# Hybrid attention and RWKV layer with merge and gated feed-forward

A Trainium2 kernel in raw Bass, and a series of changes to it. Each change is traced through the code, then its result is given.

The kernel runs one layer over 512 tokens: windowed attention with sinks, a chunked RWKV scan over head pairs, a merge, an output projection, a gated feed-forward block and a final norm. Weight tiles stream through two slots: SyncE loads them, ScalarE copies out a high part, GpSimd subtracts to get a low part, and TensorE sums three products per step into two `dense` PSUM banks. Six further banks, `R[0]` to `R[5]`, are shared in turn by attention, the RWKV products and solve, the merge, and the sums of squares. Each engine has its own program, and counting semaphores such as `g_done`, `g_read`, `lv_done` and `acc_ready` order every hand-over. VectorE and ScalarE evacuate the banks, and SyncE stores the finished `resid` tiles to `out`.

## The inputs

The reference program's inputs, by name, type and shape:

~~~text
x: float32 [1, 512, 2048]
norm_mix: float32 [1, 2048]
norm_ffn: float32 [1, 2048]
norm_final: float32 [2048]
w_in: float32 [1, 2048, 8992]
attn_sinks: float32 [1, 16]
tshift_mix: float32 [1, 3360]
decay_up: float32 [1, 64, 1024]
decay_bias: float32 [1, 1024]
iclr_up: float32 [1, 64, 1024]
iclr_bias: float32 [1, 1024]
gate_up: float32 [1, 160, 1024]
k_k: float32 [1, 1024]
k_a: float32 [1, 1024]
r_k: float32 [1, 16, 64]
lnx_w: float32 [1, 1024]
lnx_b: float32 [1, 1024]
vres_down: float32 [0, 2048, 32]
vres_mix: float32 [0, 32]
vres_up: float32 [0, 32, 1024]
vres_bias: float32 [0, 1024]
w_branch_attn: float32 [1, 1024, 2048]
w_branch_rwkv: float32 [1, 1024, 2048]
w_out: float32 [1, 2048, 2048]
ffn_gate: float32 [1, 2048, 5632]
ffn_up: float32 [1, 2048, 5632]
ffn_down: float32 [1, 5632, 2048]
~~~

## The kernel

This version passes the check below. Parts that the changes do not touch are left out, as marked.

~~~python
import math
from contextlib import ExitStack
import numpy as np
import concourse.bass as bass
from concourse import mybir
P = 128
D_MODEL, T_SEQ = 2048, 512
KD = D_MODEL // P
HEADS, HD = 16, 64
KV_HEADS = 4
GROUP = HEADS // KV_HEADS
WIDTH = HEADS * HD
KV_WIDTH = KV_HEADS * HD
PAIRS = WIDTH // P
BLOCK = 128
NB = T_SEQ // BLOCK
CHUNK = 64
CHUNKS = T_SEQ // CHUNK
LEVELS = 5
HALF = P // 2
LAMBDA = math.exp(-0.5)
DECAY_RANK, ICLR_RANK, GATE_RANK = 64, 64, 160
FFN_HIDDEN = -(-8 * D_MODEL // (3 * 256)) * 256
GROUPS_F = 4
FG = FFN_HIDDEN // P // GROUPS_F
NORM_EPS, LNX_EPS = 1e-5, 64e-5
OUT_PARTS = (1, 1, 2, 4, 4, 4)
assert sum(OUT_PARTS) == KD
SLOT = KD * P
DSLOT = FG * P
STAGES = KV_HEADS // 2
ATT_TILES = 2 + GROUP
LOW0 = STAGES * ATT_TILES
N_LOW = 3
RW0 = LOW0 + N_LOW
RW_TILES = 7
MERGE0 = RW0 + PAIRS * RW_TILES
OUT0 = MERGE0 + KD
FFN0 = OUT0 + KD
FGRP = 2 * FG + KD
C_MUK, C_MUR, C_MUV, C_DB, C_IB, C_KK, C_KA, C_RK, C_LW, C_LB = range(10)
NCST = 10
UNITS = 2 * NB
ATT_FILL = ({"scores": 6, "probs": 4, "out": 2, "first": 0}, {"first": 8, "scores": 2, "probs": 1, "out": 2})
FILL_TILE0 = (ATT_TILES, LOW0, RW0)
for _g in range(STAGES):
    assert UNITS * sum(ATT_FILL[_g].values()) - (UNITS - 1) * ATT_FILL[_g]["first"] == (FILL_TILE0[_g + 1] - FILL_TILE0[_g]) * KD
FILL = {"prep": 2, "tok": 2, "solve": 2, "level_a": 2, "level_b": 1, "rhs": 2, "u": 2, "state": 1,
        "y": 1, "center": 2}
assert (FILL["prep"] + FILL["tok"] + FILL["solve"] + LEVELS * (FILL["level_a"] + FILL["level_b"])
        + CHUNKS * (FILL["rhs"] + FILL["u"] + FILL["state"]) + FILL["y"] + FILL["center"]) == 4 * KD
def index(i, per, off):
    return i * per + off, off % 2, i * (per // 2) + off // 2
def ffn_index(g, i, off):
    off += FFN0
    return g * FGRP + i * 2 + off, off % 2, g * (FGRP // 2) + i + off // 2
class Arena:
    def __init__(self, nc, at):
        self.nc, self.at = nc, at
    def __call__(self, name, shape, dt=mybir.dt.float32):
        size = int(np.prod(shape)) * (1 if dt == mybir.dt.uint8 else 4)
        t = self.nc.alloc_sbuf_tensor_at(name, [P] + list(shape), dt, offset=self.at)
        self.at += -(-size // 32) * 32
        return t
def build_layer(nc, xT, w_slots, w_ups, w_gu, w_down, norms, pair_cst, low_mu,
                sinks, consts, scan_lq, level_masks, att_cst, out):
    f32, f32r, u8 = mybir.dt.float32, mybir.dt.float32r, mybir.dt.uint8
    ALU, ACT = mybir.AluOpType, mybir.ActivationFunctionType
    AX = mybir.AxisListType.X
    MUL, ADD, SUB = ALU.mult, ALU.add, ALU.subtract
    V, A, PE = nc.vector, nc.scalar, nc.tensor
    gates_dram = nc.dram_tensor("gates_dram", (4 * PAIRS, P, T_SEQ), f32, kind="Internal").ap()
    y_dram = nc.dram_tensor("y_dram", (2 * PAIRS, P, T_SEQ), f32, kind="Internal").ap()
    x2_dram = nc.dram_tensor("x2_dram", (KD, P, T_SEQ), f32, kind="Internal").ap()
# ... lines 75 to 91 left out
    X = start("X", [KD, T_SEQ])
# ... lines 93 to 126 left out
    Y = rw("Y", [2, NB, P])
# ... lines 128 to 132 left out
    S, SA = rw("S", [P]), rw("SA", [P])
# ... lines 134 to 146 left out
    ffn = Arena(nc, keep.at)
    resid = ffn("resid", [KD, T_SEQ])
    G_hi = ffn("G_hi", [FG, T_SEQ], f32r)
    gate_n, gate_s, hid = (ffn(n, [T_SEQ]) for n in ("gate_n", "gate_s", "hid"))
    merged_end = keep.at + 2 * KD * T_SEQ * 4
    fend = Arena(nc, merged_end + T_SEQ * 4)
    G_lo = fend("G_lo", [FG, T_SEQ], f32r)
    facc, fsq = fend("facc", [T_SEQ]), fend("fsq", [T_SEQ])
    assert ffn.at <= merged_end
    assert max(rw.at, att.at, early.at, late.at, fend.at) <= nc.sbuf_usable_end
    with ExitStack() as ctx:
        def sem(name):
            return ctx.enter_context(nc.semaphore(name))
        dense = [ctx.enter_context(nc.psum_tensor(f"dense{i}", [P, T_SEQ], f32)) for i in range(2)]
        R = [ctx.enter_context(nc.psum_tensor(f"work{i}", [P, T_SEQ], f32)) for i in range(6)]
        RA, RB = (R[3], R[5]), (R[4], R[0])
        RL = (R[2], R[0])
        raw_loaded = [sem(f"raw_loaded{s}") for s in range(2)]
        hi_ready, lo_ready = sem("hi_ready"), sem("lo_ready")
        tile_done = sem("tile_done")
        evacuated = sem("evacuated")
        cst_loaded, att_loaded, rw_loaded = sem("cst_loaded"), sem("att_loaded"), sem("rw_loaded")
        norms_loaded = sem("norms_loaded")
        x_loaded = [sem(f"x_loaded{g}") for g in range(KD // 2)]
        sq_ready, ss_done = sem("sq_ready"), sem("ss_done")
        sq_used = [sem("sq_used_even"), sem("sq_used_odd")]
        ms_ready, rms_ready = sem("ms_ready"), sem("rms_ready")
        h_hi_ready, h_lo_ready = sem("h_hi_ready"), sem("h_lo_ready")
        low_ready, shifted = sem("low_ready"), sem("shifted")
        zeroed = sem("zeroed")
        vt_done, vtok_ready = sem("vt_done"), sem("vtok_ready")
        scores_done, stats_ready, exp_done = sem("scores_done"), sem("stats_ready"), sem("exp_done")
# ... lines 179 to 186 left out
        prep_ready, bonus_done, bonus_read = sem("prep_ready"), sem("bonus_done"), sem("bonus_read")
        tok_done, tok_read, g_done, g_read = (
            sem("tok_done"), sem("tok_read"), sem("g_done"), sem("g_read"))
        l_read = sem("l_read")
        ln_done, ln_read, lv_done, lv_read = (
            sem("ln_done"), sem("ln_read"), sem("lv_done"), sem("lv_read"))
# ... lines 193 to 221 left out
        def g_bank(w):
            return ((R[3], R[4]), (R[5], R[0]))[w % 2][w // 2 % 2]
        def by_block(ap):
            return ap.rearrange("p (t n) -> p t n", t=NB)
        def R_half(bank):
            return bank[:, 0:NB * HALF].rearrange("p (t n) -> p t n", t=NB)
        def second_halves(ap, level):
            dims = "p t" if len(ap.shape) == 3 else "p"
            split = ap.rearrange(f"{dims} (g two n) -> {dims} g two n", two=2, n=2 << level)
            return split[:, :, :, 1, :] if len(ap.shape) == 3 else split[:, :, 1, :]
        def wide(ap, n):
            return ap.unsqueeze(1).to_broadcast([P, n, ap.shape[-1]])
        def tile_of(buf, m):
            return buf[:, m, :] if isinstance(m, int) else buf[:, bass.ds(m, 1), :].rearrange(
                "p a n -> p (a n)")
        class Fill:
            def __init__(self, step, counts=FILL):
                self.pos, self.step, self.counts = 0, step, counts
            def __call__(self, place):
                for _ in range(self.counts[place]):
                    self.step(self.pos // KD, self.pos % KD)
                    self.pos += 1
        block = ctx.enter_context(nc.Block())
        @block.sync
        def _(sp):
            def load(ix, src=None, cols=SLOT):
                n, s, _ = ix
                src = w_slots[n] if src is None else src
                if not (isinstance(n, int) and n < 2):
                    sp.wait_ge(lo_ready, n - 1)
                sp.dma_start(raw[s][:, 0:cols], src).then_inc(raw_loaded[s], 16)
# ... lines 253 to 270 left out
            sp.dma_start(cp_all[:], pair_cst).then_inc(rw_loaded, 16)
            def load_pair(i, u, store=True):
                p = i * 2 + u
                sp.wait_ge(ups_done, p + 1)
                sp.dma_start(ups[u % 2][:], w_ups[p]).then_inc(ups_loaded[u % 2], 16)
                for j in range(RW_TILES):
                    load(index(i, 2 * RW_TILES, RW0 + 2 + u * RW_TILES + j))
                    if j == 0 and store:
                        sp.wait_ge(y_fin, p)
                        sp.dma_start(y_dram[p + PAIRS - 1], bonus[:]).then_inc(y_stored, 16)
# ... lines 281 to 318 left out
            def load_down(g):
                with sp.Fori(0, KD // 2) as i:
                    for u in range(2):
                        load(ffn_index(g, i, 2 * FG + u), w_down[g * KD + i * 2 + u], DSLOT)
            for t in range(1, 5):
                for u in range(2):
                    load(ffn_index(0, t, u), w_gu[t * 2 + u])
                if t == 1:
                    sp.wait_ge(tile_done, FFN0)
                m = slice(4 * (t - 1), 4 * t)
                sp.dma_start(resid[:, m, :], x2_dram[m].rearrange("k p t -> p k t")
                             ).then_inc(resid_loaded, 16)
            with sp.Fori(5, FG) as t:
                for u in range(2):
                    load(ffn_index(0, t, u), w_gu[t * 2 + u])
            load_down(0)
            with sp.Fori(1, GROUPS_F) as g:
                with sp.Fori(0, FG) as t:
                    for u in range(2):
                        load(ffn_index(g, t, u), w_gu[g * (2 * FG) + t * 2 + u])
                load_down(g)
            m = 0
            for count in OUT_PARTS:
                sp.wait_ge(out_ready, m + count)
                sp.dma_start(out[m:m + count].rearrange("k p t -> p k t"), resid[:, m:m + count, :]
                             ).then_inc(out_stored, 16)
                m += count
            sp.wait_ge(out_stored, 16 * len(OUT_PARTS))
        @block.gpsimd
        def _(pool):
            def low_part(ix, cols=SLOT):
                n, s, _ = ix
                pool.wait_ge(hi_ready, n + 1)
                nc.gpsimd.tensor_tensor(wlo[s][:, 0:cols], raw[s][:, 0:cols],
                                        whi[s][:, 0:cols].bitcast(f32), SUB).then_inc(lo_ready, 1)
            pool.wait_ge(lo_ready, 1)
            low_part(index(0, 2, 1))
            nc.gpsimd.memset(sqsum[1][:], 0.0)
            for k in range(1, KD, 2):
                pool.wait_ge(sq_ready, k + 1)
                nc.gpsimd.drain()
                nc.gpsimd.tensor_tensor(sqsum[1][:], sqsum[1][:], sq[k % 4][:], ADD
                                        ).then_inc(sq_used[1], 1)
            low_part(index(0, 2, 2))
            with pool.Fori(1, MERGE0 // 2) as i:
                for u in range(2):
                    low_part(index(i, 2, 1 + u))
            assert MERGE0 % 2
            low_part(index(0, 2, MERGE0))
            low_part(index(0, 2, MERGE0 + 1))
            for k in range(PAIRS):
                pool.wait_ge(yb_hi, k + 1)
                nc.gpsimd.tensor_tensor(H_lo[:, k, :], ystage[:, k, :], H_hi[:, k, :].bitcast(f32), SUB
                                        ).then_inc(attn_lo, 1)
            with pool.Fori(1, (FFN0 - MERGE0) // 2) as i:
                for u in range(2):
                    low_part(index(i, 2, MERGE0 + u))
            with pool.Fori(0, GROUPS_F) as g:
                with pool.Fori(0, FG) as t:
                    for u in range(2):
                        low_part(ffn_index(g, t, u))
                with pool.Fori(0, KD // 2) as i:
                    for u in range(2):
                        low_part(ffn_index(g, i, 2 * FG + u), DSLOT)
        @block.scalar
        def _(act):
# ... lines 385 to 389 left out
            for s in range(2):
                act.sem_inc(gate_stored[s], 16)
                act.sem_inc(x2_stored[s], 16)
            def copy(dst, src, scale=1.0):
                return A.activation(dst, src, ACT.Copy, scale=scale)
            def split(ix, cols=SLOT):
                n, s, h = ix
                act.wait_ge(raw_loaded[s], h * 16 + 16)
                if not (isinstance(n, int) and n < 2):
                    act.wait_ge(tile_done, n - 1)
                copy(whi[s][:, 0:cols], raw[s][:, 0:cols]).then_inc(hi_ready, 1)
            act.wait_ge(norms_loaded, 16)
            def hi_part(k):
                act.wait_ge(x_loaded[k // 2], 16)
                copy(H_hi[:, k, :], X[:, k, :], norm_g[:, 0, k:k + 1]).then_inc(h_hi_ready, 1)
            def square(k):
                if k >= 4:
                    act.wait_ge(sq_used[k % 2], k // 2 - 1)
                A.activation(sq[k % 4][:], X[:, k, :], ACT.Square).then_inc(sq_ready, 1)
# ... lines 409 to 417 left out
            act.wait_ge(tile_done, 1)
            copy(kT[0][:, BLOCK:BLOCK + T_SEQ], dense[0][:]).then_inc(evacuated, 1)
            split(index(0, 2, 2))
            act.wait_ge(tile_done, 2)
            copy(vT[0][:], dense[1][:]).then_inc(evacuated, 1)
            act.wait_ge(ms_ready, 1)
            A.activation(rstd1[:], rstd1[:], ACT.Sqrt).then_inc(rms_ready, 1)
            for n in range(1, ATT_TILES):
                split(index(0, 2, n + 2))
            for g in range(STAGES):
                def next_tile(tile, k):
                    if k == KD - 1:
                        split(index(0, 2, FILL_TILE0[g] + tile + 2))
                fill = Fill(next_tile, ATT_FILL[g])
                def exps(w):
                    act.wait_ge(stats_ready, g * UNITS + w + 1)
                    for h in range(GROUP):
                        A.activation(probs[w % 2][:, h, :], probs[w % 2][:, h, :], ACT.Exp,
                                     bias=negmax[w % 2][:, h:h + 1],
                                     accum_out=rowsum[w % 2][:, h:h + 1])
                    A.activation(sinkexp[w % 2][:], sinkexp[w % 2][:], ACT.Exp).then_inc(exp_done, 1)
                act.wait_ge(vt_done, g + 1)
                act.wait_ge(zeroed, 2)
                copy(vtok[g][:, 1:NB + 1, :], by_block(R[0][:])).then_inc(vtok_ready, 1)
                exps(0)
                fill("first")
                for w in range(UNITS):
                    e, b = w // NB, w % NB
                    W = g * UNITS + w
# ... lines 447 to 449 left out
                    copy(pT[:, 0, :], R[5][:])
                    copy(pT[:, 1, :], R[0][:]).then_inc(pt_read, 1)
                    if w + 1 < UNITS:
                        exps(w + 1)
# ... lines 454 to 467 left out
            with act.Fori(0, PAIRS // 2) as i:
                for u in range(2):
                    p = i * 2 + u
                    c = cp[u]
                    def front_tile(j):
                        split(index(i, 2 * RW_TILES, RW0 + u * RW_TILES + j + 2))
# ... lines 474 to 490 left out
                    A.activation(icl[:], R[1][:], ACT.Sigmoid, bias=c[:, C_IB:C_IB + 1]
                                 ).then_inc(up_read, 1)
                    copy(gbuf[:], R[2][:]).then_inc(up_read, 1)
                    act.wait_ge(cum_ready, p + 1)
                    A.activation(a_in[:], csum[:], ACT.Exp, scale=-LAMBDA)
                    A.activation(zq[:, :, 0, :], zq[:, :, 0, :], ACT.Exp, scale=-LAMBDA)
                    A.activation(grow[:], csum[:], ACT.Exp, scale=LAMBDA).then_inc(exps_ready, 1)
                    front_tile(1)
                    act.wait_ge(kn_read, p + 1)
                    A.activation(tmp1[:], tmp1[:], ACT.Sqrt).then_inc(kn_root, 1)
                    front_tile(2)
                    fill("prep")
                    for bank, dst, count in ((R[1], btok, 1), (R[2], ktok, 2), (R[0], vtk, 3)):
                        act.wait_ge(tok_done, p * 3 + count)
                        copy(dst[:], by_block(bank[:])).then_inc(tok_read, 1)
                    fill("tok")
                    for w in range(2 * NB):
                        act.wait_ge(g_read, p * (2 * NB) + w + 1)
                        copy(Xi[:, w % 2, w // 2, :], g_bank(w)[:, 0:P]).then_inc(l_read, 1)
                    fill("solve")
                    for e in range(2):
                        act.wait_ge(ln_done, p * 2 + e + 1)
                        copy(Ln[:, e], by_block(RL[e][:])).then_inc(ln_read, 1)
                    act.wait_ge(lv_done, p + 1)
                    copy(lv[:], by_block(R[1][:])).then_inc(lv_read, 1)
                    for level in range(LEVELS):
                        for e in range(2):
                            act.wait_ge(x_done, p * (2 * LEVELS) + 2 * level + e + 1)
                            copy(Xi[:, e], by_block(RA[e][:])).then_inc(x_read, 1)
                            act.wait_ge(w1_done, p * (2 * LEVELS) + 2 * level + e + 1)
                            copy(W1[:, e], R_half(RB[e])).then_inc(w1_read, 1)
                        fill("level_a")
                        fill("level_b")
                    for n in range(CHUNKS):
                        t, lo = n // 2, CHUNK * (n % 2)
                        if n + 1 < CHUNKS:
                            end = n * CHUNK + CHUNK - 1
                            act.wait_ge(s_ready, p * CHUNKS + n + 1)
                            copy(SA[:], S[:], a_in[:, end:end + 1]).then_inc(sa_ready, 1)
                        act.wait_ge(m2_done, p * CHUNKS + n + 1)
                        copy(utok[lo:lo + CHUNK, t, :], R[3][lo:lo + CHUNK, 0:P]).then_inc(u_ready, 1)
                        if n:
                            fill("u")
# ... lines 534 to 537 left out
                    act.wait_ge(y_done, p + 1)
                    copy(csum[:], R[5][:]).then_inc(y_ready, 1)
                    fill("y")
                    act.wait_ge(cen_done, p + 1)
                    copy(kkbuf[:], R[0][:])
                    A.activation(tmp1[:], R[0][:], ACT.Square).then_inc(cen_read, 1)
                    fill("center")
# ... lines 545 to 547 left out
            for k in range(KD - 1):
                act.wait_ge(ystage_loaded[k // 2], 16)
                copy(H_hi[:, k, :], ystage[:, k, :]).then_inc(yb_hi, 1)
            act.wait_ge(y_fin, PAIRS)
            copy(H_hi[:, KD - 1, :], bonus[:]).then_inc(yb_hi, 1)
            with act.Fori(0, KD // 2) as i:
                for u in range(2):
                    m = i * 2 + u
                    split(index(i, 2, MERGE0 + u + 2))
                    act.wait_ge(mrg_ready, m + 1)
                    copy(tile_of(M_hi, m), mrg[u][:]).then_inc(m_hi_ready, 1)
            with act.Fori(0, KD // 2) as i:
                for u in range(2):
# ... lines 561 to 563 left out
                    act.dma_start(x2_dram[m], x2[u][:]).then_inc(x2_stored[u], 16)
                    act.wait_ge(acc_ready, m + 1)
                    A.activation(sqx[:], x2[u][:], ACT.Square).then_inc(x2sq_ready, 1)
                    copy(tile_of(H_hi, m), x2[u][:], norm_g[:, 1, bass.ds(m, 1)]).then_inc(x2_hi, 1)
            act.wait_ge(ms2_ready, 1)
            A.activation(rstd[:], rstd[:], ACT.Sqrt).then_inc(rms2_ready, 1)
            def hidden(g, t, cols):
                for u in range(2):
                    if u == 1:
                        hn = g * FG + t
                        act.wait_ge(gate_n_ready, hn + 1)
                        A.activation(gate_s[:], gate_n[:], ACT.Silu).then_inc(silu_ready, 1)
                    split(ffn_index(g, t, u + 2), cols)
                    if u == 1:
                        act.wait_ge(hid_ready, hn + 1)
                        copy(tile_of(G_hi, t), hid[:]).then_inc(g_hi_ready, 1)
            def last_square(m):
                act.wait_ge(fin_ready, m + 1)
                act.wait_ge(acc_ready, m + KD + 1)
                A.activation(fsq[:], tile_of(resid, m), ACT.Square).then_inc(fsq_ready, 1)
            def hidden_tiles(g):
                with act.Fori(0, FG - 1) as t:
                    hidden(g, t, SLOT)
                hidden(g, FG - 1, DSLOT)
# ... lines 588 to 604 left out
        def _(dve):
# ... lines 606 to 608 left out
            def fence():
                V.drain()
            V.memset(proj[:, 0:1], 0.0)
            V.drain().then_inc(zeroed, 1)
            dve.wait_ge(norms_loaded, 16)
            V.memset(sqsum[0][:], 0.0)
# ... lines 615 to 629 left out
            for g in range(STAGES):
                V.memset(kT[g][:, 0:BLOCK], 0.0)
                V.memset(vtok[g][:, 0, :], 0.0)
            V.drain().then_inc(zeroed, 1)
            dve.wait_ge(rms_ready, 1)
            V.reciprocal(rstd1[:], rstd1[:])
# ... lines 636 to 639 left out
            def evacuate(dst, n, s):
                dve.wait_ge(tile_done, n + 1)
                V.tensor_tensor(dst, rstd1[:], dense[s][:], MUL).then_inc(evacuated, 1)
            def evacuate_qkv(g, j):
                n = g * ATT_TILES + j
                if j == 0:
                    evacuate(kT[g][:, BLOCK:BLOCK + T_SEQ], n, n % 2)
                elif j == 1:
                    evacuate(vT[g][:], n, n % 2)
                else:
                    dve.wait_ge(tile_done, n + 1)
                    V.scalar_tensor_tensor(qT[g][:, j - 2, :], dense[n % 2][:], HD ** -0.5, rstd1[:],
                                           MUL, MUL).then_inc(evacuated, 1)
            def shift(dst, mu, scratch=tmp1):
                fence()
                cur, prev = proj[:, 1:T_SEQ + 1], proj[:, 0:T_SEQ]
                V.tensor_tensor(scratch[:], prev, cur, SUB)
                fence()
                V.scalar_tensor_tensor(dst, scratch[:], mu, cur, MUL, ADD).then_inc(shifted, 1)
# ... lines 659 to 661 left out
            for g in range(STAGES):
                def next_tile(tile, k):
                    if k < KD - 1:
                        return
                    if g + 1 < STAGES:
                        evacuate_qkv(g + 1, tile)
                    else:
                        evacuate(proj[:, 1:T_SEQ + 1], LOW0 + tile, tile % 2)
                        shift(low[tile][:], lowmu[:, tile:tile + 1])
                fill = Fill(next_tile, ATT_FILL[g])
                def stats(w):
                    e, b = w // NB, w % NB
                    W = g * UNITS + w
# ... lines 675 to 716 left out
            with dve.Fori(0, PAIRS // 2) as i:
                for u in range(2):
# ... lines 719 to 723 left out
                    def gate_step(tile, k):
                        if k < KD - 1:
                            return
                        dve.wait_ge(gate_stored[tile % 2], (p * 2 + tile // 2) * 16 + 16)
                        evacuate(gout[tile % 2][:], n0 + 3 + tile, (s0 + 3 + tile) % 2)
                    fill = Fill(gate_step)
                    zn, q = zq[:, :, 0, :], zq[:, :, 1, :]
                    V.tensor_copy(c[:], tile_of(cp_all, p))
                    V.drain().then_inc(cp_ready, 1)
                    evacuate(proj[:, 1:T_SEQ + 1], n0, s0)
                    shift(kbuf[:], col(C_MUK))
# ... lines 735 to 740 left out
                    fence()
                    V.tensor_tensor(zn, by_block(csum[:]), by_block(grow[:]), SUB).then_inc(cum_ready, 1)
                    V.tensor_scalar(tmp2[:], icl[:], 1.0, col(C_KA), SUB, MUL)
                    fence()
# ... lines 745 to 773 left out
                    for t in range(NB):
                        for e in range(2):
                            bank = g_bank(2 * t + e)
                            dve.wait_ge(g_done, p * (2 * NB) + 2 * t + e + 1)
                            V.tensor_tensor(lq[:, e, t].rearrange("p a b -> p (a b)"),
                                            bank[:, P:4 * P], lq_mask, MUL)
                            V.copy_predicated(Y[:, e, t, :], masks[:, 0:P], bank[:, 0:P]
                                              ).then_inc(g_read, 1)
                    fill("solve")
                    for level in range(LEVELS):
# ... lines 784 to 795 left out
                    for n in range(CHUNKS):
                        t, lo = n // 2, CHUNK * (n % 2)
                        dve.wait_ge(m1_done, p * CHUNKS + n + 1)
                        if n == 0:
                            dve.wait_ge(lv_read, p + 1)
                        V.tensor_tensor(rhs[lo:lo + CHUNK, t, :], lv[lo:lo + CHUNK, t, :],
                                        R[2][lo:lo + CHUNK, 0:P], ADD).then_inc(rhs_ready, 1)
# ... lines 803 to 848 left out
            with dve.Fori(0, KD // 2) as i:
                for u in range(2):
# ... lines 851 to 855 left out
                    V.tensor_tensor(x2[u][:], xin[u][:], bank[:], ADD).then_inc(bank_read, 1)
                    V.drain().then_inc(x2_ready, 1)
                    dve.wait_ge(x2sq_ready, m + 1)
                    V.tensor_tensor(sqacc[:], sqacc[:], sqx[:], ADD).then_inc(acc_ready, 1)
                    dve.wait_ge(x2_hi, m + 1)
                    V.scalar_tensor_tensor(tile_of(H_lo, m), x2[u][:], norm_g[:, 1, bass.ds(m, 1)],
                                           tile_of(H_hi, m).bitcast(f32), MUL, SUB
                                           ).then_inc(x2_lo, 1)
            dve.wait_ge(ss2_done, 1)
            V.tensor_scalar(rstd[:], R[2][:], 1.0 / D_MODEL, NORM_EPS, MUL, ADD).then_inc(ms2_ready, 1)
            dve.wait_ge(rms2_ready, 1)
            V.reciprocal(rstd[:], rstd[:])
            fence()
            def hidden_tiles(g):
                with dve.Fori(0, FG) as t:
                    n, s, _ = ffn_index(g, t, 0)
                    hn = g * FG + t
                    dve.wait_ge(tile_done, n + 1)
                    V.tensor_tensor(gate_n[:], rstd[:], dense[s][:], MUL).then_inc(bank_read, 1)
                    V.drain().then_inc(gate_n_ready, 1)
                    dve.wait_ge(tile_done, n + 2)
                    V.tensor_tensor(hid[:], rstd[:], dense[1 - s][:], MUL).then_inc(bank_read, 1)
                    fence()
                    dve.wait_ge(silu_ready, hn + 1)
                    V.tensor_tensor(hid[:], hid[:], gate_s[:], MUL).then_inc(hid_ready, 1)
                    dve.wait_ge(g_hi_ready, hn + 1)
                    V.tensor_tensor(tile_of(G_lo, t), hid[:], tile_of(G_hi, t).bitcast(f32), SUB
                                    ).then_inc(g_lo_ready, 1)
            def down_tile(g, i, u):
                n, s, _ = ffn_index(g, i, 2 * FG + u)
                m = i * 2 + u
                dve.wait_ge(tile_done, n + 1)
                V.tensor_tensor(tile_of(resid, m), tile_of(resid, m), dense[s][:], ADD
                                ).then_inc(bank_read, 1)
            with dve.Fori(0, GROUPS_F - 1) as g:
                hidden_tiles(g)
                dve.wait_ge(resid_loaded, 64)
                with dve.Fori(0, KD // 2) as i:
                    for u in range(2):
                        down_tile(g, i, u)
            hidden_tiles(GROUPS_F - 1)
            V.memset(facc[:], 0.0)
            fence()
            def last_down(i, u, add=True):
                down_tile(GROUPS_F - 1, i, u)
                V.drain().then_inc(fin_ready, 1)
                if add:
                    dve.wait_ge(fsq_ready, i * 2 + u + 1)
                    V.tensor_tensor(facc[:], facc[:], fsq[:], ADD).then_inc(acc_ready, 1)
            with dve.Fori(0, KD // 2 - 1) as i:
                for u in range(2):
                    last_down(i, u)
            last_down(KD // 2 - 1, 0)
            last_down(KD // 2 - 1, 1, False)
            dve.wait_ge(ss2_done, 2)
            V.tensor_scalar(rstd[:], R[2][:], 1.0 / D_MODEL, NORM_EPS, MUL, ADD).then_inc(ms2_ready, 1)
            dve.wait_ge(rms2_ready, 2)
            V.reciprocal(rstd[:], rstd[:])
            fence()
            for m in range(KD):
                V.scalar_tensor_tensor(resid[:, m, :], resid[:, m, :], norm_g[:, 2, m:m + 1], rstd[:],
                                       MUL, MUL).then_inc(out_ready, 1)
        @block.tensor
        def _(pe):
            pe.sem_inc(pt_done, 2)
            pe.sem_inc(pv_done, 1)
            pe.sem_inc(ups_done, 2)
            def steps(s, bank, ks, first, last, hi=H_hi, lo=H_lo, w0=0):
                for k in ks:
                    wk = slice((k - w0) * P, (k - w0 + 1) * P)
                    PE.matmul(bank[:], whi[s][:, wk], hi[:, k, :], start=(k == first), stop=False)
                    PE.matmul(bank[:], whi[s][:, wk], lo[:, k, :], start=False, stop=False)
                    done = PE.matmul(bank[:], wlo[s][:, wk], hi[:, k, :], start=False, stop=(k == last))
                return done
            def front_tile(ix):
                n, s, _ = ix
                pe.wait_ge(lo_ready, n + 1)
                pe.wait_ge(evacuated, n + 1)
                steps(s, dense[s], range(KD), 0, KD - 1).then_inc(tile_done, 1)
# ... lines 935 to 954 left out
            for g in range(STAGES):
                def next_tile(tile, k):
                    n, s, _ = index(0, 2, FILL_TILE0[g] + tile)
                    if k == 0:
                        pe.wait_ge(lo_ready, n + 1)
                        pe.wait_ge(evacuated, n + 1)
                    done = steps(s, dense[s], [k], 0, KD - 1)
                    if k == KD - 1:
                        done.then_inc(tile_done, 1)
                fill = Fill(next_tile, ATT_FILL[g])
                def scores(w):
                    e, b = w // NB, w % NB
                    pe.wait_ge(pv_read, g * UNITS + w + 1)
                    rows = slice(e * HD, e * HD + HD)
                    for h in range(GROUP):
                        done = PE.matmul(
                            R[1 + 2 * (w % 2) + h // 2][:, (h % 2) * 2 * BLOCK:(h % 2 + 1) * 2 * BLOCK],
                            qT[g][rows, h, b * BLOCK:(b + 1) * BLOCK],
                            kT[g][rows, b * BLOCK:(b + 2) * BLOCK], start=True, stop=True)
                    done.then_inc(scores_done, 1)
# ... lines 975 to 981 left out
                for w in range(UNITS):
                    e, b = w // NB, w % NB
                    W = g * UNITS + w
# ... lines 985 to 1005 left out
            with pe.Fori(0, PAIRS // 2) as i:
                for u in range(2):
                    p = i * 2 + u
                    heads = [slice(e * HD, e * HD + HD) for e in range(2)]
                    def tile_ix(j):
                        return index(i, 2 * RW_TILES, RW0 + u * RW_TILES + j)
                    def gate_step(tile, k):
                        n, s, _ = tile_ix(3 + tile)
                        if k == 0:
                            pe.wait_ge(lo_ready, n + 1)
                            pe.wait_ge(evacuated, n + 1)
                        done = steps(s, dense[s], [k], 0, KD - 1)
                        if k == KD - 1:
                            done.then_inc(tile_done, 1)
# ... lines 1020 to 1027 left out
                    PE.matmul(R[0][:], up[0:64, 0, :], low[0][0:64, :], start=True, stop=True)
                    PE.matmul(R[1][:], up[64:128, 0, :], low[0][64:128, :], start=True, stop=True)
                    PE.matmul(R[2][:], up[:, 1, :], low[1][:], start=True, stop=False)
                    rest = GATE_RANK - P
                    PE.matmul(R[2][:], up[0:rest, 2, :], low[2][0:rest, :], start=False, stop=True
                              ).then_inc(ups_done, 1)
                    front_tile(tile_ix(1))
                    pe.wait_ge(ksq_ready, p + 1)
                    PE.matmul(R[3][:], head_ones, tmp1[:], start=True, stop=True).then_inc(kn_done, 1)
                    front_tile(tile_ix(2))
                    fill("prep")
                    pe.wait_ge(prep_ready, p + 1)
                    PE.matmul(R[3][:], head_ones, tmp2[:], start=True, stop=True).then_inc(bonus_done, 1)
                    for bank, src in ((R[1], icl), (R[2], kap), (R[0], vbuf)):
                        if src is vbuf:
                            pe.wait_ge(shifted, p * 3 + N_LOW + 3)
                        for t in range(NB):
                            done = PE.transpose(bank[:, t * P:(t + 1) * P], src[:, t * P:(t + 1) * P],
                                                ident)
                        done.then_inc(tok_done, 1)
                    fill("tok")
                    pe.wait_ge(bonus_read, p + 1)
                    pe.wait_ge(tok_read, p * 3 + 3)
                    for t in range(NB):
                        for e in range(2):
                            w = 2 * t + e
                            bank = g_bank(w)
                            if w >= 4:
                                pe.wait_ge(l_read, p * (2 * NB) + w - 3)
                            tok = slice(t * P, (t + 1) * P)
                            both = zq[heads[e], t].rearrange("p a n -> p (a n)")
                            PE.matmul(bank[:, 0:2 * P], icl[heads[e], tok], both, start=True, stop=True)
                            PE.matmul(bank[:, 2 * P:4 * P], kap[heads[e], tok], both,
                                      start=True, stop=True).then_inc(g_done, 1)
                    fill("solve")
                    pe.wait_ge(g_read, (p + 1) * (2 * NB))
                    for t in range(NB):
                        for e in range(2):
                            done = PE.matmul(R[1][:, t * P + e * HD:t * P + e * HD + HD],
                                             lq[:, e, t, 1, :], vtk[:, t, heads[e]],
                                             start=True, stop=True)
                    done.then_inc(lv_done, 1)
                    pe.wait_ge(l_read, (p + 1) * (2 * NB))
                    for e in range(2):
                        for t in range(NB):
                            done = PE.transpose(RL[e][:, t * P:(t + 1) * P], Xi[:, e, t, :], ident)
                        done.then_inc(ln_done, 1)
                    for level in range(LEVELS):
                        done_l = p * (2 * LEVELS) + 2 * level
                        for e in range(2):
                            if level:
                                pe.wait_ge(p2_read, done_l - 2 + e + 1)
                            for t in range(NB):
                                done = PE.transpose(RA[e][:, t * P:(t + 1) * P], Y[:, e, t, :], ident)
                            done.then_inc(x_done, 1)
                            if not level:
                                pe.wait_ge(ln_read, p * 2 + e + 1)
                            for t in range(NB):
                                if level < LEVELS - 1:
                                    done = PE.matmul(RB[e][:, t * HALF:(t + 1) * HALF], Ln[:, e, t, :],
                                                     second_halves(Y[:, e, t, :], level),
                                                     start=True, stop=True)
                                    continue
                                for lo in (0, CHUNK):
                                    mid, c0 = lo + CHUNK // 2, t * HALF + lo // 2
                                    done = PE.matmul(RB[e][lo:mid, c0:c0 + CHUNK // 2],
                                                     Ln[:, e, t, lo:mid],
                                                     Y[:, e, t, mid:lo + CHUNK], start=True, stop=True)
                            done.then_inc(w1_done, 1)
                        fill("level_a")
# ... lines 1098 to 1114 left out
                    for n in range(CHUNKS):
# ... lines 1116 to 1130 left out
                        if n + 1 < CHUNKS:
                            PE.matmul(R[4][:, 0:P], btok[here, t, :], utok[here, t, :],
                                      start=True, stop=False)
                            PE.matmul(R[4][:, 0:P], ktok[here, t, :], vtk[here, t, :],
                                      start=False, stop=True).then_inc(m3_done, 1)
                        if n % 2:
                            for e in range(2):
# ... lines 1138 to 1146 left out
                    pe.wait_ge(y_ready, p + 1)
                    PE.matmul(R[0][:], head_center, csum[:], start=True, stop=True).then_inc(cen_done, 1)
                    fill("center")
                    pe.wait_ge(cen_read, p + 2)
                    PE.matmul(R[1][:], head_mean, tmp1[:], start=True, stop=True).then_inc(var_done, 1)
            pe.wait_ge(evacuated, MERGE0 + 2)
            pe.wait_ge(cen_read, PAIRS + 1)
# ... lines 1154 to 1157 left out
            def merge_steps(u, half, ks):
                lo_done, flag = ((attn_lo, attn_half), (rwkv_lo, tile_done))[half]
                for k in ks:
                    pe.wait_ge(lo_done, k + 1)
                    done = steps((MERGE0 + u) % 2, halves[u][half], [half * PAIRS + k],
                                 half * PAIRS, half * PAIRS + PAIRS - 1)
                    if k == PAIRS - 1:
                        done.then_inc(flag, 1)
# ... lines 1166 to 1178 left out
            def later_tile(ix, ks=KD, hi=H_hi, lo=H_lo):
                n, s, _ = ix
                pe.wait_ge(lo_ready, n + 1)
                pe.wait_ge(bank_read, n - OUT0 + 1)
                steps(s, dense[s], range(ks), 0, ks - 1, hi, lo).then_inc(tile_done, 1)
            def tile_as_ready(ix, ready, count, depth=KD, hi=H_hi, lo=H_lo):
                n, s, _ = ix
                pe.wait_ge(lo_ready, n + 1)
                pe.wait_ge(bank_read, n - OUT0 + 1)
                pe.wait_ge(ready, count - 1)
                steps(s, dense[s], range(depth - 1), 0, depth - 1, hi, lo)
                pe.wait_ge(ready, count)
                steps(s, dense[s], [depth - 1], 0, depth - 1, hi, lo).then_inc(tile_done, 1)
            tile_as_ready(index(0, 2, OUT0), m_lo_ready, KD, KD, M_hi, M_lo)
# ... lines 1193 to 1196 left out
            def down_tiles(g):
                tile_as_ready(ffn_index(g, 0, 2 * FG), g_lo_ready, g * FG + FG, FG, G_hi, G_lo)
                later_tile(ffn_index(g, 0, 2 * FG + 1), FG, G_hi, G_lo)
                with pe.Fori(1, KD // 2) as i:
                    for u in range(2):
                        later_tile(ffn_index(g, i, 2 * FG + u), FG, G_hi, G_lo)
            tile_as_ready(ffn_index(0, 0, 0), x2_lo, KD)
            PE.matmul(R[2][:], ones, sqacc[:], start=True, stop=True).then_inc(ss2_done, 1)
            later_tile(ffn_index(0, 0, 1))
            with pe.Fori(1, FG) as t:
                for u in range(2):
                    later_tile(ffn_index(0, t, u))
            down_tiles(0)
            with pe.Fori(1, GROUPS_F) as g:
                with pe.Fori(0, FG) as t:
                    for u in range(2):
                        later_tile(ffn_index(g, t, u))
                down_tiles(g)
            pe.wait_ge(acc_ready, 2 * KD)
            PE.matmul(R[2][:], ones, facc[:], start=True, stop=False)
            pe.wait_ge(fsq_ready, KD)
            PE.matmul(R[2][:], ones, fsq[:], start=False, stop=True).then_inc(ss2_done, 1)
def _tiles(w):
    k, n = w.shape
    return np.ascontiguousarray(w.reshape(k // P, P, n // P, P).transpose(2, 1, 0, 3)).reshape(n // P, P, k)
def _shape_constants():
    i = np.arange(P)
    eye = np.eye(P, dtype=np.float32)
    head = (i[:, None] // HD == i[None, :] // HD).astype(np.float32)
    consts = np.stack([eye, np.ones((P, P), np.float32), head, head / HD, eye - head / HD], 1)
    s, t = i[:, None], i[None, :]
    same = s // CHUNK == t // CHUNK
    lq_mask = np.stack([same & (t >= s), same & (t > s), same & (t >= s)], 1).astype(np.float32)
    scan = np.broadcast_to((np.arange(T_SEQ) % CHUNK != 0).astype(np.float32), (P, T_SEQ))
    scan_lq = np.concatenate([scan, lq_mask.reshape(P, 3 * P)], 1)
    levels = []
    for l in range(LEVELS + 1):
# ... lines 1234 to 1245 left out
def kernel(**inputs):
# ... lines 1247 to 1295 left out
    args = {n: nc.dram_tensor(n, v.shape, mybir.dt.from_np(v.dtype), kind="ExternalInput").ap()
            for n, v in arrays.items()}
    out = nc.dram_tensor("out", (KD, P, T_SEQ), mybir.dt.float32, kind="ExternalOutput").ap()
# ... lines 1299 to 1302 left out
~~~

## The check

Each version is built for the chip and then run in the instruction-level simulator with its race detector on. The run must end, and the outputs must be finite and agree with the reference within bounds. A version can fail by a data race (a PSUM bank conflict among them), a semaphore race, a deadlock, NaN or inf, wrong values, a read of memory that it has not written, or a refusal by the build. The simulator fills memory that was never written with NaN and refuses most reads of bytes that still belong to an earlier tile.

## Change 1, to the kernel above

~~~diff
--- before.py
+++ after.py
@@ -24,8 +24,6 @@
 GROUPS_F = 4
 FG = FFN_HIDDEN // P // GROUPS_F
 NORM_EPS, LNX_EPS = 1e-5, 64e-5
-OUT_PARTS = (1, 1, 2, 4, 4, 4)
-assert sum(OUT_PARTS) == KD
 SLOT = KD * P
 DSLOT = FG * P
 STAGES = KV_HEADS // 2
@@ -160,7 +158,6 @@
         dense = [ctx.enter_context(nc.psum_tensor(f"dense{i}", [P, T_SEQ], f32)) for i in range(2)]
         R = [ctx.enter_context(nc.psum_tensor(f"work{i}", [P, T_SEQ], f32)) for i in range(6)]
         RA, RB = (R[3], R[5]), (R[4], R[0])
-        RL = (R[2], R[0])
         raw_loaded = [sem(f"raw_loaded{s}") for s in range(2)]
         hi_ready, lo_ready = sem("hi_ready"), sem("lo_ready")
         tile_done = sem("tile_done")
@@ -337,13 +334,11 @@
                     for u in range(2):
                         load(ffn_index(g, t, u), w_gu[g * (2 * FG) + t * 2 + u])
                 load_down(g)
-            m = 0
-            for count in OUT_PARTS:
-                sp.wait_ge(out_ready, m + count)
-                sp.dma_start(out[m:m + count].rearrange("k p t -> p k t"), resid[:, m:m + count, :]
-                             ).then_inc(out_stored, 16)
-                m += count
-            sp.wait_ge(out_stored, 16 * len(OUT_PARTS))
+            for g in range(4):
+                sp.wait_ge(out_ready, 4 * g + 4)
+                sp.dma_start(out[4 * g:4 * g + 4].rearrange("k p t -> p k t"),
+                             resid[:, 4 * g:4 * g + 4, :]).then_inc(out_stored, 16)
+            sp.wait_ge(out_stored, 64)
         @block.gpsimd
         def _(pool):
             def low_part(ix, cols=SLOT):
@@ -505,14 +500,14 @@
                         copy(dst[:], by_block(bank[:])).then_inc(tok_read, 1)
                     fill("tok")
                     for w in range(2 * NB):
-                        act.wait_ge(g_read, p * (2 * NB) + w + 1)
+                        act.wait_ge(g_done, p * (2 * NB) + w + 1)
                         copy(Xi[:, w % 2, w // 2, :], g_bank(w)[:, 0:P]).then_inc(l_read, 1)
                     fill("solve")
                     for e in range(2):
                         act.wait_ge(ln_done, p * 2 + e + 1)
-                        copy(Ln[:, e], by_block(RL[e][:])).then_inc(ln_read, 1)
+                        copy(Ln[:, e], by_block(R[1 + e][:])).then_inc(ln_read, 1)
                     act.wait_ge(lv_done, p + 1)
-                    copy(lv[:], by_block(R[1][:])).then_inc(lv_read, 1)
+                    copy(lv[:], by_block(R[3][:])).then_inc(lv_read, 1)
                     for level in range(LEVELS):
                         for e in range(2):
                             act.wait_ge(x_done, p * (2 * LEVELS) + 2 * level + e + 1)
@@ -896,17 +891,13 @@
             hidden_tiles(GROUPS_F - 1)
             V.memset(facc[:], 0.0)
             fence()
-            def last_down(i, u, add=True):
-                down_tile(GROUPS_F - 1, i, u)
-                V.drain().then_inc(fin_ready, 1)
-                if add:
-                    dve.wait_ge(fsq_ready, i * 2 + u + 1)
+            with dve.Fori(0, KD // 2) as i:
+                for u in range(2):
+                    m = i * 2 + u
+                    down_tile(GROUPS_F - 1, i, u)
+                    V.drain().then_inc(fin_ready, 1)
+                    dve.wait_ge(fsq_ready, m + 1)
                     V.tensor_tensor(facc[:], facc[:], fsq[:], ADD).then_inc(acc_ready, 1)
-            with dve.Fori(0, KD // 2 - 1) as i:
-                for u in range(2):
-                    last_down(i, u)
-            last_down(KD // 2 - 1, 0)
-            last_down(KD // 2 - 1, 1, False)
             dve.wait_ge(ss2_done, 2)
             V.tensor_scalar(rstd[:], R[2][:], 1.0 / D_MODEL, NORM_EPS, MUL, ADD).then_inc(ms2_ready, 1)
             dve.wait_ge(rms2_ready, 2)
@@ -1053,6 +1044,7 @@
                             w = 2 * t + e
                             bank = g_bank(w)
                             if w >= 4:
+                                pe.wait_ge(g_read, p * (2 * NB) + w - 3)
                                 pe.wait_ge(l_read, p * (2 * NB) + w - 3)
                             tok = slice(t * P, (t + 1) * P)
                             both = zq[heads[e], t].rearrange("p a n -> p (a n)")
@@ -1061,17 +1053,17 @@
                                       start=True, stop=True).then_inc(g_done, 1)
                     fill("solve")
                     pe.wait_ge(g_read, (p + 1) * (2 * NB))
+                    pe.wait_ge(l_read, (p + 1) * (2 * NB))
+                    for e in range(2):
+                        for t in range(NB):
+                            done = PE.transpose(R[1 + e][:, t * P:(t + 1) * P], Xi[:, e, t, :], ident)
+                        done.then_inc(ln_done, 1)
                     for t in range(NB):
                         for e in range(2):
-                            done = PE.matmul(R[1][:, t * P + e * HD:t * P + e * HD + HD],
+                            done = PE.matmul(R[3][:, t * P + e * HD:t * P + e * HD + HD],
                                              lq[:, e, t, 1, :], vtk[:, t, heads[e]],
                                              start=True, stop=True)
                     done.then_inc(lv_done, 1)
-                    pe.wait_ge(l_read, (p + 1) * (2 * NB))
-                    for e in range(2):
-                        for t in range(NB):
-                            done = PE.transpose(RL[e][:, t * P:(t + 1) * P], Xi[:, e, t, :], ident)
-                        done.then_inc(ln_done, 1)
                     for level in range(LEVELS):
                         done_l = p * (2 * LEVELS) + 2 * level
                         for e in range(2):
@@ -1212,10 +1204,8 @@
                     for u in range(2):
                         later_tile(ffn_index(g, t, u))
                 down_tiles(g)
-            pe.wait_ge(acc_ready, 2 * KD)
-            PE.matmul(R[2][:], ones, facc[:], start=True, stop=False)
-            pe.wait_ge(fsq_ready, KD)
-            PE.matmul(R[2][:], ones, fsq[:], start=False, stop=True).then_inc(ss2_done, 1)
+            pe.wait_ge(acc_ready, 2 * KD + 1)
+            PE.matmul(R[2][:], ones, facc[:], start=True, stop=True).then_inc(ss2_done, 1)
 def _tiles(w):
     k, n = w.shape
     return np.ascontiguousarray(w.reshape(k // P, P, n // P, P).transpose(2, 1, 0, 3)).reshape(n // P, P, k)
~~~

The change stores `out` in four equal parts, adds the last square into `facc`, moves the `Ln` transposes to `R[1]` and `R[2]` and the `lv` product to `R[3]`, and starts the `Xi` copies on `g_done`. Two things are to be checked: whether the `lv` copy from `R[3]` finishes before `RA[0]` is written, and whether ScalarE and VectorE may both read a `g_bank` after `g_done`.

TensorE puts the `lv` product in `R[3]`, raises `lv_done`, and enters level 0. There `if level:` skips the `p2_read` wait, so the next writes are four transposes of `Y[:, 0, t, :]` into `RA[0]`, which is `R[3]` again. ScalarE copies `R[3]` into `lv` behind two `Ln` copies, and TensorE passes no wait on `lv_read` between the product and those transposes. Reader and writer are unordered here, but late in the pair.

Earlier in the pair, `g_bank(0)` is also `R[3]`. Its second matmul raises `g_done` to `p * 8 + 1`. VectorE waits for that count, reads columns 128 to 511 with `tensor_tensor` and 0 to 127 with `copy_predicated`, then raises `g_read`. ScalarE now waits for the same `g_done` count and copies columns 0 to 127 into `Xi`.

The added `g_read` wait holds back TensorE, not ScalarE. The Trainium skill's page "PSUM — Partial Sum Buffer" counts two engines reading one bank and quadrant together as a collision. At `w = 0` the two reads race in `R[3]`, before the `lv` product exists.

Verdict: it fails with a data race.

Result: the version failed with a data race.

~~~text
PsumBankConflict: PSUM bank conflict (core 0): Activation READ(work3) and the earlier DVE READ(work3) both use PSUM bank 5, partitions 0-31, and nothing orders them: the earlier instruction is DVE instruction #310 and engine Activation is only synchronized with DVE instructions through #308. Two engines may not access one 2048-byte PSUM bank within the same 32-partition quadrant at the same time, reads included and whether or not their bytes overlap (here partitions 0-127 on DVE and 0-127 on Activation): the bank is one single-ported RAM per partition and the hardware does not arbitrate. On trn2 the NEFF runs to completion and NRT reports TRAINIUM_NC_ERROR_TYPE_PSUM_COLLISION (NRT_EXEC_COMPLETED_WITH_ERR, code 1004), a colliding read can return corrupted data and a colliding Activation or DVE write is mostly dropped; measured for every pairing of a PE write, an Activation read or write and a DVE read or write in one block, clean across quadrants and across banks. Order the two with a semaphore wait, or put them on different banks. (neuron-cc's scheduler fences such pairs, in a pass concourse does not run; Tile serializes the accesses to each PSUM bank.)
[cut]
~~~

## Change 2, to the kernel above

~~~diff
--- before.py
+++ after.py
@@ -24,8 +24,6 @@
 GROUPS_F = 4
 FG = FFN_HIDDEN // P // GROUPS_F
 NORM_EPS, LNX_EPS = 1e-5, 64e-5
-OUT_PARTS = (1, 1, 2, 4, 4, 4)
-assert sum(OUT_PARTS) == KD
 SLOT = KD * P
 DSLOT = FG * P
 STAGES = KV_HEADS // 2
@@ -337,13 +335,11 @@
                     for u in range(2):
                         load(ffn_index(g, t, u), w_gu[g * (2 * FG) + t * 2 + u])
                 load_down(g)
-            m = 0
-            for count in OUT_PARTS:
-                sp.wait_ge(out_ready, m + count)
-                sp.dma_start(out[m:m + count].rearrange("k p t -> p k t"), resid[:, m:m + count, :]
-                             ).then_inc(out_stored, 16)
-                m += count
-            sp.wait_ge(out_stored, 16 * len(OUT_PARTS))
+            for g in range(4):
+                sp.wait_ge(out_ready, 4 * g + 4)
+                sp.dma_start(out[4 * g:4 * g + 4].rearrange("k p t -> p k t"),
+                             resid[:, 4 * g:4 * g + 4, :]).then_inc(out_stored, 16)
+            sp.wait_ge(out_stored, 64)
         @block.gpsimd
         def _(pool):
             def low_part(ix, cols=SLOT):
@@ -896,17 +892,13 @@
             hidden_tiles(GROUPS_F - 1)
             V.memset(facc[:], 0.0)
             fence()
-            def last_down(i, u, add=True):
-                down_tile(GROUPS_F - 1, i, u)
-                V.drain().then_inc(fin_ready, 1)
-                if add:
-                    dve.wait_ge(fsq_ready, i * 2 + u + 1)
+            with dve.Fori(0, KD // 2) as i:
+                for u in range(2):
+                    m = i * 2 + u
+                    down_tile(GROUPS_F - 1, i, u)
+                    V.drain().then_inc(fin_ready, 1)
+                    dve.wait_ge(fsq_ready, m + 1)
                     V.tensor_tensor(facc[:], facc[:], fsq[:], ADD).then_inc(acc_ready, 1)
-            with dve.Fori(0, KD // 2 - 1) as i:
-                for u in range(2):
-                    last_down(i, u)
-            last_down(KD // 2 - 1, 0)
-            last_down(KD // 2 - 1, 1, False)
             dve.wait_ge(ss2_done, 2)
             V.tensor_scalar(rstd[:], R[2][:], 1.0 / D_MODEL, NORM_EPS, MUL, ADD).then_inc(ms2_ready, 1)
             dve.wait_ge(rms2_ready, 2)
@@ -1061,9 +1053,14 @@
                                       start=True, stop=True).then_inc(g_done, 1)
                     fill("solve")
                     pe.wait_ge(g_read, (p + 1) * (2 * NB))
+                    pe.wait_ge(l_read, (p + 1) * (2 * NB))
+                    for e in range(2):
+                        for t in range(NB):
+                            done = PE.transpose(R[1 + e][:, t * P:(t + 1) * P], Xi[:, e, t, :], ident)
+                        done.then_inc(ln_done, 1)
                     for t in range(NB):
                         for e in range(2):
-                            done = PE.matmul(R[1][:, t * P + e * HD:t * P + e * HD + HD],
+                            done = PE.matmul(R[3][:, t * P + e * HD:t * P + e * HD + HD],
                                              lq[:, e, t, 1, :], vtk[:, t, heads[e]],
                                              start=True, stop=True)
                     done.then_inc(lv_done, 1)
@@ -1212,10 +1209,8 @@
                     for u in range(2):
                         later_tile(ffn_index(g, t, u))
                 down_tiles(g)
-            pe.wait_ge(acc_ready, 2 * KD)
-            PE.matmul(R[2][:], ones, facc[:], start=True, stop=False)
-            pe.wait_ge(fsq_ready, KD)
-            PE.matmul(R[2][:], ones, fsq[:], start=False, stop=True).then_inc(ss2_done, 1)
+            pe.wait_ge(acc_ready, 2 * KD + 1)
+            PE.matmul(R[2][:], ones, facc[:], start=True, stop=True).then_inc(ss2_done, 1)
 def _tiles(w):
     k, n = w.shape
     return np.ascontiguousarray(w.reshape(k // P, P, n // P, P).transpose(2, 1, 0, 3)).reshape(n // P, P, k)
~~~

The change stores `out` in four equal parts, adds the last square into `facc`, and has TensorE transpose `Xi` into `R[1 + e]` and put the `lv` product in `R[3]`, ahead of the existing `RL` transposes. Two things are to be checked: whether the bank that ScalarE copies into `lv` holds that product, and whether `ln_done` rises by the count per pair that its waits assume.

ScalarE's line is still `copy(lv[:], by_block(R[1][:]))`, released by `lv_done`. TensorE now fills `R[1]` with four 128-column transposes of `Xi[:, 0, t, :]`, the whole 512-column bank, and writes the product to `R[3]` before raising `lv_done`. So `lv` would receive a transposed `Xi` instead of the product. That is a fault of values, and it comes after the `Ln` copies on ScalarE.

The new loop raises `ln_done` twice, and the old loop into `RL[e]` raises it twice more, so a pair adds 4. ScalarE still waits for `p * 2 + e + 1`, which allows 2 per pair. In pair 0 the wait for 1 is met once the `e = 0` transposes into `R[1]` are done.

ScalarE then copies `RL[0]`, which is `R[2]`, into `Ln[:, 0]`. TensorE's next four transposes, `e = 1` of the new loop, write `R[1 + e]`, also `R[2]`, and raise `ln_done` to 2 only after the last. ScalarE has waited for 1 alone, so its read of `R[2]` and those writes race, ahead of the `lv` copy.

Verdict: it fails with a data race.

Result: the version failed with a data race.

~~~text
PsumBankConflict: PSUM bank conflict (core 0): Activation READ(work2) and the earlier PE WRITE(work2) both use PSUM bank 4, partitions 0-31, and nothing orders them: the earlier instruction is PE instruction #1158 and engine Activation is only synchronized with PE instructions through #1154. Two engines may not access one 2048-byte PSUM bank within the same 32-partition quadrant at the same time, reads included and whether or not their bytes overlap (here partitions 0-127 on PE and 0-127 on Activation): the bank is one single-ported RAM per partition and the hardware does not arbitrate. On trn2 the NEFF runs to completion and NRT reports TRAINIUM_NC_ERROR_TYPE_PSUM_COLLISION (NRT_EXEC_COMPLETED_WITH_ERR, code 1004), a colliding read can return corrupted data and a colliding Activation or DVE write is mostly dropped; measured for every pairing of a PE write, an Activation read or write and a DVE read or write in one block, clean across quadrants and across banks. Order the two with a semaphore wait, or put them on different banks. (neuron-cc's scheduler fences such pairs, in a pass concourse does not run; Tile serializes the accesses to each PSUM bank.)
[cut]
~~~

## Change 3, to the kernel above

~~~diff
--- before.py
+++ after.py
@@ -24,8 +24,6 @@
 GROUPS_F = 4
 FG = FFN_HIDDEN // P // GROUPS_F
 NORM_EPS, LNX_EPS = 1e-5, 64e-5
-OUT_PARTS = (1, 1, 2, 4, 4, 4)
-assert sum(OUT_PARTS) == KD
 SLOT = KD * P
 DSLOT = FG * P
 STAGES = KV_HEADS // 2
@@ -160,7 +158,6 @@
         dense = [ctx.enter_context(nc.psum_tensor(f"dense{i}", [P, T_SEQ], f32)) for i in range(2)]
         R = [ctx.enter_context(nc.psum_tensor(f"work{i}", [P, T_SEQ], f32)) for i in range(6)]
         RA, RB = (R[3], R[5]), (R[4], R[0])
-        RL = (R[2], R[0])
         raw_loaded = [sem(f"raw_loaded{s}") for s in range(2)]
         hi_ready, lo_ready = sem("hi_ready"), sem("lo_ready")
         tile_done = sem("tile_done")
@@ -337,13 +334,11 @@
                     for u in range(2):
                         load(ffn_index(g, t, u), w_gu[g * (2 * FG) + t * 2 + u])
                 load_down(g)
-            m = 0
-            for count in OUT_PARTS:
-                sp.wait_ge(out_ready, m + count)
-                sp.dma_start(out[m:m + count].rearrange("k p t -> p k t"), resid[:, m:m + count, :]
-                             ).then_inc(out_stored, 16)
-                m += count
-            sp.wait_ge(out_stored, 16 * len(OUT_PARTS))
+            for g in range(4):
+                sp.wait_ge(out_ready, 4 * g + 4)
+                sp.dma_start(out[4 * g:4 * g + 4].rearrange("k p t -> p k t"),
+                             resid[:, 4 * g:4 * g + 4, :]).then_inc(out_stored, 16)
+            sp.wait_ge(out_stored, 64)
         @block.gpsimd
         def _(pool):
             def low_part(ix, cols=SLOT):
@@ -510,9 +505,9 @@
                     fill("solve")
                     for e in range(2):
                         act.wait_ge(ln_done, p * 2 + e + 1)
-                        copy(Ln[:, e], by_block(RL[e][:])).then_inc(ln_read, 1)
+                        copy(Ln[:, e], by_block(R[1 + e][:])).then_inc(ln_read, 1)
                     act.wait_ge(lv_done, p + 1)
-                    copy(lv[:], by_block(R[1][:])).then_inc(lv_read, 1)
+                    copy(lv[:], by_block(R[3][:])).then_inc(lv_read, 1)
                     for level in range(LEVELS):
                         for e in range(2):
                             act.wait_ge(x_done, p * (2 * LEVELS) + 2 * level + e + 1)
@@ -896,17 +891,13 @@
             hidden_tiles(GROUPS_F - 1)
             V.memset(facc[:], 0.0)
             fence()
-            def last_down(i, u, add=True):
-                down_tile(GROUPS_F - 1, i, u)
-                V.drain().then_inc(fin_ready, 1)
-                if add:
-                    dve.wait_ge(fsq_ready, i * 2 + u + 1)
+            with dve.Fori(0, KD // 2) as i:
+                for u in range(2):
+                    m = i * 2 + u
+                    down_tile(GROUPS_F - 1, i, u)
+                    V.drain().then_inc(fin_ready, 1)
+                    dve.wait_ge(fsq_ready, m + 1)
                     V.tensor_tensor(facc[:], facc[:], fsq[:], ADD).then_inc(acc_ready, 1)
-            with dve.Fori(0, KD // 2 - 1) as i:
-                for u in range(2):
-                    last_down(i, u)
-            last_down(KD // 2 - 1, 0)
-            last_down(KD // 2 - 1, 1, False)
             dve.wait_ge(ss2_done, 2)
             V.tensor_scalar(rstd[:], R[2][:], 1.0 / D_MODEL, NORM_EPS, MUL, ADD).then_inc(ms2_ready, 1)
             dve.wait_ge(rms2_ready, 2)
@@ -1053,6 +1044,7 @@
                             w = 2 * t + e
                             bank = g_bank(w)
                             if w >= 4:
+                                pe.wait_ge(g_read, p * (2 * NB) + w - 3)
                                 pe.wait_ge(l_read, p * (2 * NB) + w - 3)
                             tok = slice(t * P, (t + 1) * P)
                             both = zq[heads[e], t].rearrange("p a n -> p (a n)")
@@ -1061,17 +1053,17 @@
                                       start=True, stop=True).then_inc(g_done, 1)
                     fill("solve")
                     pe.wait_ge(g_read, (p + 1) * (2 * NB))
+                    pe.wait_ge(l_read, (p + 1) * (2 * NB))
+                    for e in range(2):
+                        for t in range(NB):
+                            done = PE.transpose(R[1 + e][:, t * P:(t + 1) * P], Xi[:, e, t, :], ident)
+                        done.then_inc(ln_done, 1)
                     for t in range(NB):
                         for e in range(2):
-                            done = PE.matmul(R[1][:, t * P + e * HD:t * P + e * HD + HD],
+                            done = PE.matmul(R[3][:, t * P + e * HD:t * P + e * HD + HD],
                                              lq[:, e, t, 1, :], vtk[:, t, heads[e]],
                                              start=True, stop=True)
                     done.then_inc(lv_done, 1)
-                    pe.wait_ge(l_read, (p + 1) * (2 * NB))
-                    for e in range(2):
-                        for t in range(NB):
-                            done = PE.transpose(RL[e][:, t * P:(t + 1) * P], Xi[:, e, t, :], ident)
-                        done.then_inc(ln_done, 1)
                     for level in range(LEVELS):
                         done_l = p * (2 * LEVELS) + 2 * level
                         for e in range(2):
@@ -1212,10 +1204,8 @@
                     for u in range(2):
                         later_tile(ffn_index(g, t, u))
                 down_tiles(g)
-            pe.wait_ge(acc_ready, 2 * KD)
-            PE.matmul(R[2][:], ones, facc[:], start=True, stop=False)
-            pe.wait_ge(fsq_ready, KD)
-            PE.matmul(R[2][:], ones, fsq[:], start=False, stop=True).then_inc(ss2_done, 1)
+            pe.wait_ge(acc_ready, 2 * KD + 1)
+            PE.matmul(R[2][:], ones, facc[:], start=True, stop=True).then_inc(ss2_done, 1)
 def _tiles(w):
     k, n = w.shape
     return np.ascontiguousarray(w.reshape(k // P, P, n // P, P).transpose(2, 1, 0, 3)).reshape(n // P, P, k)
~~~

The change stores `out` in four equal parts, adds the last square into `facc`, moves the `Ln` transposes to `R[1]` and `R[2]` and the `lv` product to `R[3]`, and adds a `g_read` wait. Two things are to be checked: whether `acc_ready` reaches exactly `2 * KD + 1` when `facc` is complete, and whether `R[3]` is read into `lv` before the first-level transposes write `RA[0]`.

The `x2` loop adds sixteen squares into `sqacc`, one `acc_ready` each. ScalarE's first wait there, `m + 1` with `m = 0`, needs one count before any of them. The kernel before the edit reads `facc` safely at 32, covering 16 and fifteen final adds, so that earlier count is exactly one. With sixteen final adds the total is 1 + 16 + 16 = 33, which is `2 * KD + 1`. The sum is complete when TensorE reads it.

TensorE writes the `lv` product over `R[3]` and raises `lv_done`. Its next instructions are level 0 with `e = 0`: `if level:` is false, so it transposes `Y[:, 0, t, :]` for four blocks into `RA[0]`, which is `R[3]`, and raises `x_done`. The `ln_read` wait stands after these transposes.

ScalarE first copies `R[1]` and `R[2]` into `Ln`, then waits for `lv_done` and copies `R[3]` into `lv`. That wait covers TensorE up to the product, not the transposes after it. TensorE's writes to `RA[0]` need no `lv_read`, so they race with the copy, and `lv` can receive transposed `Y`.

Verdict: it fails with a data race.

Result: the version failed with a data race.

~~~text
PsumBankConflict: PSUM bank conflict (core 0): Activation READ(work3) and the earlier PE WRITE(work3) both use PSUM bank 5, partitions 0-31, and nothing orders them: the earlier instruction is PE instruction #1170 and engine Activation is only synchronized with PE instructions through #1166. Two engines may not access one 2048-byte PSUM bank within the same 32-partition quadrant at the same time, reads included and whether or not their bytes overlap (here partitions 0-127 on PE and 0-127 on Activation): the bank is one single-ported RAM per partition and the hardware does not arbitrate. On trn2 the NEFF runs to completion and NRT reports TRAINIUM_NC_ERROR_TYPE_PSUM_COLLISION (NRT_EXEC_COMPLETED_WITH_ERR, code 1004), a colliding read can return corrupted data and a colliding Activation or DVE write is mostly dropped; measured for every pairing of a PE write, an Activation read or write and a DVE read or write in one block, clean across quadrants and across banks. Order the two with a semaphore wait, or put them on different banks. (neuron-cc's scheduler fences such pairs, in a pass concourse does not run; Tile serializes the accesses to each PSUM bank.)
[cut]
~~~

## Change 4, to the kernel above

~~~diff
--- before.py
+++ after.py
@@ -896,17 +896,13 @@
             hidden_tiles(GROUPS_F - 1)
             V.memset(facc[:], 0.0)
             fence()
-            def last_down(i, u, add=True):
-                down_tile(GROUPS_F - 1, i, u)
-                V.drain().then_inc(fin_ready, 1)
-                if add:
-                    dve.wait_ge(fsq_ready, i * 2 + u + 1)
+            with dve.Fori(0, KD // 2) as i:
+                for u in range(2):
+                    m = i * 2 + u
+                    down_tile(GROUPS_F - 1, i, u)
+                    V.drain().then_inc(fin_ready, 1)
+                    dve.wait_ge(fsq_ready, m + 1)
                     V.tensor_tensor(facc[:], facc[:], fsq[:], ADD).then_inc(acc_ready, 1)
-            with dve.Fori(0, KD // 2 - 1) as i:
-                for u in range(2):
-                    last_down(i, u)
-            last_down(KD // 2 - 1, 0)
-            last_down(KD // 2 - 1, 1, False)
             dve.wait_ge(ss2_done, 2)
             V.tensor_scalar(rstd[:], R[2][:], 1.0 / D_MODEL, NORM_EPS, MUL, ADD).then_inc(ms2_ready, 1)
             dve.wait_ge(rms2_ready, 2)
@@ -1212,10 +1208,8 @@
                     for u in range(2):
                         later_tile(ffn_index(g, t, u))
                 down_tiles(g)
-            pe.wait_ge(acc_ready, 2 * KD)
-            PE.matmul(R[2][:], ones, facc[:], start=True, stop=False)
-            pe.wait_ge(fsq_ready, KD)
-            PE.matmul(R[2][:], ones, fsq[:], start=False, stop=True).then_inc(ss2_done, 1)
+            pe.wait_ge(acc_ready, 2 * KD + 1)
+            PE.matmul(R[2][:], ones, facc[:], start=True, stop=True).then_inc(ss2_done, 1)
 def _tiles(w):
     k, n = w.shape
     return np.ascontiguousarray(w.reshape(k // P, P, n // P, P).transpose(2, 1, 0, 3)).reshape(n // P, P, k)
~~~

The change makes VectorE add all sixteen final squares into `facc` in one loop, and replaces TensorE's two accumulating matmuls on `facc` and `fsq` with one on `facc`. Two things are to be checked: whether `acc_ready` reaches `2 * KD + 1` only after the last add into `facc`, and whether each `fsq` is read before `last_square` overwrites it.

In the `x2` loop ScalarE waits for `acc_ready` of `m + 1` before square `m`, and sixteen `sqacc` adds raise it once each, so one count stands before the first square. The kernel before the edit covers fifteen final adds with a wait for 32. A larger starting count would release that wait too early, so the start is exactly one. The new loop makes 8 trips of 2 adds, and the last brings 1 + 16 + 16 = 33, or `2 * KD + 1`. The increment rides on the add, and the Trainium skill's page "PSUM — Partial Sum Buffer" states that such updates fire on completion. The single matmul reads all sixteen squares.

`last_square(m)` waits for `fin_ready` of `m + 1` and `acc_ready` of `m + 17`. The add for tile `m - 1` brings the count to `m + 17`, so the previous `fsq` has been read. Add `m` waits for `fsq_ready` of `m + 1`, hence for the new square. `V.drain()` separates successive `facc` adds, and each wait names an earlier step. The matmul raises `ss2_done` to 2, which VectorE awaits.

Verdict: it passes the check.

Result: the version passed the check.
